# A change to a kernel

A Trainium2 kernel in raw Bass. Each change is traced through the code before it is run; then its result is given, and at the end why.

## The inputs

From the reference program:

~~~python
D_MODEL = 1024
BATCH = 1
SEQ = 512
DEPTH = 1
HEAD_DIM = 128
DN_HEADS = D_MODEL // 256
DN_WIDTH = DN_HEADS * HEAD_DIM
CONV_WIDTH = 4
CHUNK = 64
SWA_GROUPS = ((128, 1), (512, 4), (2048, 16))
N_GROUPS = 3
SWA_HEADS = D_MODEL // 256
SWA_WIDTH = SWA_HEADS * HEAD_DIM
ROPE_DIM = HEAD_DIM // 4
ROPE_THETA = 500000.0
N_BRANCHES = 2
EPS = 1e-6
NEG_INF = -1e30
IN_SIZES = (3 * DN_WIDTH, DN_WIDTH, DN_HEADS, DN_HEADS,
            N_GROUPS * SWA_WIDTH, N_GROUPS * SWA_WIDTH, N_GROUPS * SWA_WIDTH, SWA_WIDTH,
            N_BRANCHES * D_MODEL)
IN_COLS = sum(IN_SIZES)
DEPTH_2 = 2
N_MEM = 256
GRID_W = 64
Q_BLOCK = 128
NEG_INF_2 = -1e30
D_FF = 2816
MLA_HEADS = 8
MLA_Q_LORA = 256
MLA_KV_LORA = 128
MLA_NOPE = 64
MLA_ROPE = 32
MLA_QK = MLA_NOPE + MLA_ROPE
MLA_V = 64
ROPE_THETA_2 = 10000.0
SWA_HEADS_2 = 4
SWA_KV_HEADS = 2
SWA_GROUP = SWA_HEADS_2 // SWA_KV_HEADS
SWA_DH = 64
SWA_WINDOW = 128
NA_HEADS = 4
NA_DH = 64
NA_KR = 8
NA_KC = 16
MEM_HEADS = 4
def setup_inputs(seed=0):
    out = dict(first_inputs(seed))
    for name, value in second_inputs(seed + 1).items():
        if name != "x":
            out[name + "_2"] = value
    return out
def setup_inputs(seed=0):
    import zlib
    import numpy as np
    out = dict(_drawn_inputs(seed))
    spreads = {}
    factors = {'norm_w': 3.901,
     'dn_dt_bias': 8.0,
     'dn_norm_w': 5.719,
     'q_norm_w': 8.0,
     'k_norm_w': 8.0,
     'ffn1_norm_2': 4.515,
     'mla_q_norm_2': 6.844,
     'mla_kv_norm_2': 3.129,
     'mla_q_gain_2': 6.515,
     'mla_k_gain_2': 6.236,
     'swa_q_gain_2': 8.0,
     'swa_k_gain_2': 8.0,
     'swa_sink_2': 6.525,
     'na_q_gain_2': 8.0,
     'na_k_gain_2': 8.0,
     'mem_norm_x_2': 8.0,
     'mem_norm_m_2': 8.0,
     'mem_q_gain_2': 8.0,
     'mem_k_gain_2': 8.0,
     'ffn2_norm_2': 7.004}
    for name, (base, spread) in spreads.items():
        noise = np.random.default_rng([zlib.crc32(name.encode()), seed]).standard_normal(out[name].shape)
        drawn = base * np.exp(spread * noise) if base else spread * noise
        out[name] = __import__('jax').numpy.asarray(drawn.astype(out[name].dtype))
    for name, factor in factors.items():
        out[name] = (out[name] * factor).astype(out[name].dtype)
    return out
~~~

## The kernel

This version passes the check below. Parts that the changes do not touch are left out, as marked.

~~~python
import itertools
from contextlib import ExitStack, contextmanager
import numpy as np
import concourse.bass as bass
from concourse import mybir
F32 = mybir.dt.float32
F32R = mybir.dt.float32r
ALU = mybir.AluOpType
ACT = mybir.ActivationFunctionType
AX = mybir.AxisListType
P = 128
T = 512
TT = T // P
D = 1024
KT = D // P
EPS = 1e-6
# ... lines 17 to 20 left out
HD = 128
NH = 4
# ... lines 23 to 25 left out
NG = 3
# ... lines 27 to 34 left out
DH = 64
# ... lines 36 to 47 left out
    def ready(self, s, k=1):
        self.count.setdefault((s.name, "ready"), self.credit.get(s.name, 0))
        return self._next((s.name, "ready"), k)
    def passed(self, s, value):
        self.count[(s.name, "ready")] = value
    def free(self, s, k=1):
        return self._next((s.name, "free"), k)
    @contextmanager
    def loop(self, engine, n, ready=(), free=()):
        per = {(s.name, "ready"): k for s, k in ready} | {(s.name, "free"): k for s, k in free}
        for s, _ in ready:
            self.count.setdefault((s.name, "ready"), self.credit.get(s.name, 0))
        before = {k: self.count.get(k, 0) for k in per}
        with engine.Fori(0, n) as turn:
            self.turn, self.per = turn, per
            yield turn
            self.turn, self.per = None, {}
        for k, moved in per.items():
            assert self.count.get(k, 0) - before[k] == moved, (k, self.count.get(k, 0) - before[k], moved)
            self.count[k] = before[k] + n * moved
# ... lines 68 to 89 left out
    def __init__(self, nc, sc, banks, xT, ones, own_h=True, slot=SLOT):
        self.nc, self.banks, self.xT, self.ones = nc, banks, xT, ones
# ... lines 92 to 96 left out
        self.sq = sc.sb("squares", 2, T)
        self.rstd = sc.sb("rstd", T)
        self.w_full = [sc.sem(f"w_full{i}") for i in range(RING)]
        self.strip_done = sc.sem("strip_done", RING)
# ... lines 101 to 106 left out
        self.squared = sc.sem("squared")
# ... lines 108 to 124 left out
def norm_pool(e, seen, sh, src, width=T, wait_x=True, first=False, also=None):
# ... lines 126 to 137 left out
        sq = sh.tile_sq[:, k % 2, 0:width]
# ... lines 139 to 143 left out
def norm_pe(e, seen, sh, width=T):
# ... lines 145 to 159 left out
def norm_act(e, seen, sh, width=T, rstd=None):
# ... lines 161 to 167 left out
def norm_dve(e, seen, sh, src, out, gain, done, width=T, tiles=KT):
# ... lines 169 to 209 left out
        self.w_hi_done = sc.sem("w_hi_done")
        self.w_lo_done = sc.sem("w_lo_done")
# ... lines 212 to 225 left out
        self.w_hi_done = sc.sem("w_hi_done")
        self.w_lo_done = sc.sem("w_lo_done")
# ... lines 228 to 231 left out
def split_strip_act(e, seen, sh, hv, at, width):
    e.wait_ge(sh.w_full[at % RING], seen.ready(sh.w_full[at % RING], 16))
    e.copy(hv.high(at)[:, 0:width], sh.ring[:, at % RING, 0:width]).then_inc(hv.w_hi_done, 1)
def split_strip_dve(e, seen, sh, hv, at, width):
    e.wait_ge(hv.w_hi_done, seen.ready(hv.w_hi_done))
    e.tensor_tensor(hv.low(at)[:, 0:width], sh.ring[:, at % RING, 0:width],
                    hv.high(at)[:, 0:width].bitcast(F32), ALU.subtract).then_inc(hv.w_lo_done, 1)
# ... lines 239 to 245 left out
def halves_here(e, seen, sh, hv, at, mixed=False):
# ... lines 247 to 258 left out
def ffn_pe(e, seen, sh, hv, at, more_norm=None):
# ... lines 260 to 302 left out
def h_high_act(e, sh, gain, done, hi, k, x_written=None):
# ... lines 304 to 306 left out
def h_low_dve(e, seen, sh, hv, gain, k, hi=None, lo=None):
# ... lines 308 to 312 left out
def ffn_act(e, seen, sh, hv, at, next_width=None, next_gain=None, x_before=2, norm=None, next_square=None):
# ... lines 314 to 356 left out
def ffn_dve(e, seen, sh, hv, at, next_width=None, next_gain=None, norm=None, residual=None):
# ... lines 358 to 407 left out
    def __init__(self, sc, sq=None, tmp=None, sum_banks=(2, 3)):
        self.sum_banks = sum_banks
        self.g = sc.sb("gained", 2, T)
        self.sq = sc.sb("job_squares", 2, T) if sq is None else sq
        self.rs = sc.sb("job_rstd", 2, T)
        self.tmp = sc.sb("rope_tmp", T) if tmp is None else tmp
        self.squared = sc.sem("job_squared")
        self.gained = sc.sem("job_gained", 2)
        self.summed = sc.sem("job_summed", 2)
        self.lned = sc.sem("job_lned")
        self.rstd = sc.sem("job_rstd_done", len(sum_banks))
        self.roped = sc.sem("job_roped")
        self.done = sc.sem("job_done", 2)
def jobs_pe_steps(e, seen, sh, jb, at, jobs, hv=None, mixed=False, early=(), sum_banks=None):
    banks = sh.banks
# ... lines 423 to 457 left out
def jobs_pe(e, seen, sh, jb, at, jobs, hv=None, mixed=False):
# ... lines 459 to 461 left out
def jobs_act_steps(e, seen, sh, jb, jobs, hv=None, at=0, early=(), sum_banks=None):
# ... lines 463 to 488 left out
def jobs_act(e, seen, sh, jb, jobs, hv=None, at=0):
    for _ in jobs_act_steps(e, seen, sh, jb, jobs, hv, at):
        pass
def jobs_dve_steps(e, seen, sh, jb, jobs, hv=None, at=0, count_strips=False, early=()):
# ... lines 493 to 547 left out
def jobs_dve(e, seen, sh, jb, jobs, hv=None, at=0):
    for _ in jobs_dve_steps(e, seen, sh, jb, jobs, hv, at):
        pass
def jobs_loop(sh, jb, at, jobs, hv=None):
# ... lines 552 to 596 left out
    banks = sh.banks
# ... lines 598 to 602 left out
        for q, k, nk, bias in units[u]["segs"]:
# ... lines 604 to 656 left out
def attn_act_steps(e, seen, sh, at_, units):
    banks = sh.banks
    seg = [0]
    chunk = [0]
    def exps(u):
# ... lines 662 to 664 left out
        src = at_.sc[:, u % 2, 0:nk] if unit["segs"][0][3] is not None else \
# ... lines 666 to 670 left out
        if unit.get("sink") is not None and unit["last"]:
            e.activation(at_.es[:, s - TT + 1:s + 1], at_.nm[:, s - TT + 1:s + 1], ACT.Exp,
                         bias=unit["sink"]).then_inc(at_.sunk, 1)
# ... lines 674 to 694 left out
def attn_dve_steps(e, seen, sh, at_, units, finish):
    banks = sh.banks
    seg = [0]
    def maxima(u):
# ... lines 699 to 701 left out
        if unit["segs"][0][3] is not None:
# ... lines 703 to 724 left out
            src = at_.sc[:, u % 2, 0:nk]
        else:
            e.wait_ge(at_.scored, seen.ready(at_.scored))
            src = banks[at_.sb_[seg[0] % len(at_.sb_)]][:, 0:nk]
# ... lines 729 to 767 left out
def attn_loop(at_, units, n_store, sinks=0):
# ... lines 769 to 771 left out
    bias = units[0]["segs"][0][3] is not None
# ... lines 773 to 804 left out
def layers_program(nc, banks, xT, const, A, out, stored):
    credit = {}
    with ExitStack() as ctx:
        sc = Scope(nc, ctx, "L", credit)
        c = lambda name: const[:, CONSTS[name][0]:CONSTS[name][0] + CONSTS[name][1]]
        ones, ones64, ident = c("ones"), c("ones64"), c("ident")
        sh = Shared(nc, sc, banks, xT, ones, own_h=False)
        with ExitStack() as ffn_memory:
            hv = Halves(sc, ffn_memory, sh.ring_lo)
        jb = Jobs(sc, hv.tmp, hv.up, (2,))
# ... lines 815 to 850 left out
        v_done = sc.sem("v_done")
# ... lines 852 to 880 left out
        def k_parts(n_strips, ks, cols, src, width=T):
# ... lines 882 to 894 left out
        def plan(layer):
# ... lines 896 to 898 left out
            for h in range(MLA_HEADS):
                tile = 2 * (h % 4)
                mix_jobs.append(dict(parts=[[(0, cq[:, 0, :]), (P, cq[:, 1, :])]], rows=(0, P), width=T,
                                     ones=(ones, QK2), scale=1.0 / QK2, gain=scaled_qg[:, layer, 0:1], rope="own", cos_sin=cs2,
# ... lines 903 to 909 left out
            pair = dict(split=False, rows=(0, P), ones=(ones64, P), scale=1.0 / DH)
# ... lines 911 to 913 left out
            for i in range(4):
                mix_jobs.append(q_job(i, scaled_qg[:, layer, 1 + i // 2:2 + i // 2], h_parts, grid=i >= 2, number=jobs_before + 1 + len(mix_jobs),
                                      zeros=[(qk[DH:P, 2 * i, :], padded), (odd_q[i][0:DH, :], padded)]))
                mix_jobs.append(dict(pair, parts=h_parts, halves=True, width=T, gain=g("swak" if i < 2 else "nak"),
                                     by=sh.rstd, dest=(qk[:, 2 * i + 1, :], P), grid=i >= 2,
                                     number=jobs_before + 1 + len(mix_jobs)))
# ... lines 920 to 928 left out
            def units(kind):
                out = []
                for h in range(MLA_HEADS if kind == "mla" else 4):
                    for t in range(TT):
                        tok = slice(t * P, (t + 1) * P)
                        k0, k1, bias, slot = 0, TT, None, h % 4 * TT + t
                        if kind == "mla":
# ... lines 936 to 938 left out
                            needs = [(jb.done, jobs_before + 2 * h + 2)] + (
                                [(v_done, layer * (2 * TT + 2) + 2 * TT)] if h == 0 else [])
                        else:
# ... lines 942 to 944 left out
                            needs = [(jb.done, jobs_before + 2 * MLA_HEADS + tile + 2), (padded, layer * 8 + tile + 2)]
                        if kind in ("swa", "na"):
                            k0, k1 = max(0, t - 1), min(TT, t + 2)
                        if kind == "swa":
# ... lines 949 to 951 left out
                            bias = swa_bias[:, h, base:base + (k1 - k0) * P]
                        if kind == "na":
                            v = lambda kt, h=h: v_sna[:, kt, h * DH + P:(h + 1) * DH + P]
                            base = (0, 2 * P, 2 * P, 5 * P)[t]
                            bias = na_bias[:, h, base:base + (k1 - k0) * P]
                        if kind == "mem":
                            k1 = NMEM // P
                            v = lambda kt, h=h: v_mem[:, kt, h * DH:(h + 1) * DH]
                            needs = [(jb.done, jobs_before + 2 * MLA_HEADS + 8 + 3 + h // 2)]
                        out.append(dict(segs=[(q, k[:, k0 * P:k1 * P], (k1 - k0) * P, bias)],
                                        vs=[v(kt) for kt in range(k0, k1)], slot=slot, dv=DH,
                                        out=(h // 2 % 2, (h % 2 * TT + t) * DH), first=(h % 2 == 0 and t == 0),
                                        needs=needs if t == 0 and (h % 2 == 0 or kind == "mla") else [],
# ... lines 965 to 989 left out
        with nc.Block() as block:
# ... lines 991 to 1158 left out
            def _(e):
# ... lines 1160 to 1166 left out
                for layer in range(LAYERS):
# ... lines 1168 to 1176 left out
                    def raw_square(k):
                        if k > 0:
                            e.wait_ge(raw_read, seen.free(raw_read))
                        e.activation(sh.sq[:, k % 2, :] if k else raw_sum, xT[:, k, :], ACT.Square,
                                     scale=g("block")[:, k:k + 1]).then_inc(raw_sq, 1)
# ... lines 1182 to 1203 left out
                    def latent_rstd(n, bank, dst):
                        e.wait_ge(sh.sum_mm, seen.ready(sh.sum_mm, n))
                        e.activation(dst[:, :], banks[bank][:, :], ACT.Ln, scale=1.0 / (n * P),
                                     bias=EPS).then_inc(sh.ln_done, 1)
# ... lines 1208 to 1450 left out
            def _(e):
# ... lines 1452 to 1460 left out
                for layer in range(LAYERS):
                    if layer == 0:
                        norm_pool(e, seen, sh, xT, wait_x=False, first=True)
# ... lines 1464 to 1481 left out
CONSTS2 = {}
_n = 0
for _name, _w in (("cos", T), ("sin", T), ("win", NG * T)):
# ... lines 1485 to 1517 stand in the diff
    pe, act, dve = [], [], []
    for t in range(TT):
        dve += [("gU", t), ("bI", t), ("mask", t)]
    for t in range(TT):
        pe += [("gc_rows", t), ("beta_rows", t)]
        dve += [("expo", t)]
        act += [("decay", t), ("exp_gc", t)]
    for t in range(TT):
        pe.append(("kk", t))
        dve += [("kk_decay", t), ("LT", t)]
    for t in range(TT):
        pe += [("qk", t), ("k_tok", t), ("v_tok", t)]
        dve += [("aT", t), ("qe", t), ("kbe", t), ("kd", t), ("vb", t)]
    for lv in range(LEVELS):
        for i in range(TT + 1):
            if i < TT:
                pe.append(("E", lv, i))
                dve.append(("CT", lv, i))
            if i > 0 and lv > 0:
                act.append(("E", lv, i - 1))
                if lv < LEVELS - 1:
                    pe.append(("X", lv, i - 1))
# ... lines 1540 to 1552 left out
def delta_last_reader(name):
    what, rest = name[0], name[1:]
# ... lines 1555 to 1561 left out
V_FIRST = 1 + 16 + 4
def block1_program(nc, banks, xT, x_lo, const, A):
    credit = {}
    with ExitStack() as ctx:
        sc = Scope(nc, ctx, "B", credit)
        c = lambda name: const[:, CONSTS[name][0]:CONSTS[name][0] + CONSTS[name][1]]
        ones, ident = c("ones"), c("ident")
        sh = Shared(nc, sc, banks, xT, ones, slot=KT * P)
        jb = Jobs(sc)
        zs = sc.sb("silu_z", 2 * NH, T)
        val_first = sc.sb("first_values", TT, NH * HD)
        hv = Halves1(sc, sh.ring_lo)
# ... lines 1574 to 1592 left out
        dn, at = place(0, 12, T)
        dn_v, dn_q, dn_k = dn[:, 0:4, :], dn[:, 4:8, :], dn[:, 8:12, :]
        aT, at = place(at, TT, 512)
        LT, at = place(at, TT, 512)
        Dm, at = place(at, TT, 512)
        DT, at = place(at, TT, 512)
        egc, at = place(at, TT, 512)
        kbe, at = place(at, TT, 512)
        kd, at = place(at, TT, 512)
        vb, at = place(at, TT, 512)
        gU, at = place(at, 2, 512)
        bI, at = place(at, 2, 512)
        vnew, state = jb.g, jb.sq
        ba_rows = jb.tmp[0:8, :]
        val, at = place(4 * T, TT, (NG - 1) * 512)
        qk, at = place(at, 12, T)
# ... lines 1609 to 1612 left out
        o_tok, at = place(at, TT, 512)
# ... lines 1614 to 1630 left out
        gn_dve = sc.sem("gate_numbers_dve")
        gn_pe = sc.sem("gate_numbers_pe")
        tap = sc.sem("conv_tap")
        conv_done = sc.sem("conv_done", 3)
        conv_act = sc.sem("conv_silu", 3)
        z_done = sc.sem("z_done", 1)
        pe_s = sc.sem("delta_pe")
        act_s = sc.sem("delta_act")
        dve_s = sc.sem("delta_dve")
# ... lines 1640 to 1642 left out
        v_done = sc.sem("v_done")
# ... lines 1644 to 1658 left out
        renorm_qk = [dict(src=dn[:, 4 + i, :], scale=1.0, factor=HD ** -0.5 if i < 4 else 1.0) for i in range(8)]
        renorm_o = [dict(src=dn[:, i, :], scale=1.0 / HD, factor=g("o")) for i in range(4)]
        sw_jobs = []
        for h in range(NH):
            for gi in range(NG):
                for r in range(2):
                    sw_jobs.append(dict(halves=True, rows=(0, P), width=T, ones=(ones, P), scale=1.0 / HD,
                                        parts=[[(k * P, (sh.h_hi[:, k, :], x_lo[:, k, :])) for k in range(KT)]],
                                        gain=(qg if r == 0 else g("k"))[:, gi:gi + 1], rope="blocks",
# ... lines 1668 to 1673 stand in the diff
                segs, vs = [], []
                for gi in range(NG):
                    k0 = max(0, t - 1) if gi == 0 else 0
                    j = (h % 2 * NG + gi) * 2
                    nk = (t + 1 - k0) * P
                    j0 = (k0 - t + 3) * P
                    segs.append((qk[:, j, t * P:(t + 1) * P], qk[:, j + 1, k0 * P:(t + 1) * P], nk,
                                 win[:, gi, j0:j0 + nk]))
                    v, c0 = (val, (gi - 1) * NH * HD) if gi else (val_first, 0)
                    vs += [v[:, kt, h * HD + c0:(h + 1) * HD + c0] for kt in range(k0, t + 1)]
                sw_units.append(dict(segs=segs, vs=vs, slot=h % 2 * TT + t, dv=HD, out=(0, t * HD), first=(t == 0),
                                     needs=[(jb.done, 2 + 8 + 4 + 6 * (h + 1))] if t == 0 else []))
# ... lines 1686 to 1693 left out
        number = {"pe": {n: i + 1 for i, n in enumerate(pe_order)},
                  "act": {n: i + 1 for i, n in enumerate(act_order)},
                  "dve": {n: i + 1 for i, n in enumerate(dve_order)}}
        sem_of = {"pe": pe_s, "act": act_s, "dve": dve_s}
        def step_wait(e, engine, *name):
            e.wait_ge(sem_of[engine], number[engine][name])
        tok = lambda t: slice(t * P, (t + 1) * P)
        hd = lambda h: slice(h * P, (h + 1) * P)
        with nc.Block() as block:
# ... lines 1703 to 1739 left out
            def _(e):
# ... lines 1741 to 1760 left out
                with seen.loop(e, NH, ready=[(hv.w_lo_done, 4)], free=[(conv_done, 3), (z_done, 1)]):
                    for i in range(4):
                        free = conv_done if i < 3 else z_done
# ... lines 1764 to 1767 left out
                                           k == 0, k == KT - 1)
                        mm.then_inc(sh.strip_done, 1)
                at += 16
                e.wait_ge(gn_dve, 5)
# ... lines 1772 to 1782 stand in the diff
                    cols = slice(k * 512, (k + 1) * 512)
                    return three_mm(e, bank[:, :], sh.h_hi[:, kk, tok(t)], x_lo[:, kk, tok(t)],
                                    hv.high(s)[:, cols], hv.low(s)[:, cols], start, stop)
                def attention_z(n, piece):
                    if piece == 0 and n >= 2:
                        e.wait_ge(z_done, 1 + NH + n - 1)
                    if piece == 0:
                        halves_here(e, seen, sh, hv, z_at + n)
                    for k in (2 * piece, 2 * piece + 1):
                        mm = halves_mm(e, banks[6 + n % 2][:, :], hv, z_at + n, k, sh.h_hi[:, k, :], x_lo[:, k, :],
# ... lines 1793 to 1798 stand in the diff
                            e.wait_ge(z_done, 1 + NH + 3 + t)
                        else:
                            e.wait_ge(v_done, t - 1)
                    for i in (2 * half, 2 * half + 1):
                        if t == 0:
                            halves_here(e, seen, sh, hv, v_at + i)
                        for k in range(2):
                            mm = values_mm(e, banks[6 + t % 2], v_at + i, 2 * i + k, k, t, i == 0 and k == 0,
# ... lines 1807 to 1811 left out
                done = [0]
                def bank_for(*name):
                    i = done[0]
                    assert pe_order[i] == name, (pe_order[i], name)
                    done[0] += 1
                    if bank_before[i] is not None:
                        engine, reader = delta_last_reader(pe_order[bank_before[i]])
                        step_wait(e, engine, *reader)
                    return banks[bank_no[i]]
                for t in range(TT):
                    for what, src, need in (("gc_rows", gU, "gU"), ("beta_rows", bI, "bI")):
                        bank = bank_for(what, t)
                        step_wait(e, "dve", need, t)
                        e.matmul(bank[:, :], ones, src[:, t % 2, :], start=True, stop=True).then_inc(pe_s, 1)
                def keys_times(what, t, b):
                    bank = bank_for(what, t)
# ... lines 1828 to 1833 stand in the diff
                    keys_times("qk", t, dn_q)
                    for what, a in (("k_tok", dn_k), ("v_tok", dn_v)):
                        bank = bank_for(what, t)
# ... lines 1837 to 1846 stand in the diff
                            if lv:
                                step_wait(e, "dve", "DT", lv - 1, i)
                            for h in range(NH):
                                mm = e.matmul(bank[:, hd(h)], gU[:, i % 2, hd(h)],
                                              Dm[:, i, hd(h)] if lv else ident, start=True, stop=True)
                            mm.then_inc(pe_s, 1)
                        if i > 0 and lv > 0:
                            t = i - 1
                            if lv < LEVELS - 1:
                                bank = bank_for("X", lv, t)
                                step_wait(e, "act", "E", lv, t)
# ... lines 1858 to 1862 left out
                            step_wait(e, "act", "E", lv, t)
# ... lines 1864 to 1875 left out
                for ck in range(T // CHUNK):
# ... lines 1877 to 1879 left out
                    if ck:
                        step_wait(e, "dve", "S", ck - 1)
                    step_wait(e, "act", "w", t)
# ... lines 1883 to 1888 left out
                    step_wait(e, "dve", "vn", ck)
# ... lines 1890 to 1895 left out
                        e.matmul(bank[:, cols], state[:, ck % 2, hd(h)], dn_q[:, h, ck * CHUNK:(ck + 1) * CHUNK],
                                 start=True, stop=False)
                        mm = e.matmul(bank[:, cols], vnew[R, ck % 2, hd(h)], aT[R, t, h * P + r:h * P + r + CHUNK],
                                      start=False, stop=True)
# ... lines 1900 to 1918 stand in the diff
                e.wait_ge(at_.o_done, 1 + NH)
                at += 24
                for f in range(NH):
# ... lines 1922 to 1925 left out
                with seen.loop(e, KT // 2, ready=[(hv.w_lo_done, 8)], free=[(merged_done, 2)]):
# ... lines 1927 to 1950 left out
            def _(e):
# ... lines 1952 to 1972 left out
                e.copy(ba_rows[:, :], banks[5][0:8, :]).then_inc(ba_copied, 1)
# ... lines 1974 to 1979 left out
                e.activation(num(BETA), num(T0), ACT.Exp, scale=-1.0).then_inc(gn_act, 1)
                e.wait_ge(gn_dve, 1)
                e.activation(num(T2), num(T2), ACT.Exp).then_inc(gn_act, 1)
                e.wait_ge(gn_act, 3)
                e.activation(num(T2), num(T2), ACT.Ln, bias=1.0).then_inc(gn_act, 1)
                e.activation(num(T3), g("a_log"), ACT.Exp).then_inc(gn_act, 1)
                with seen.loop(e, NH, ready=[(sh.strip_done, 4), (conv_done, 3)] + [(s, 16) for s in sh.w_full]) as it:
                    for i in range(4):
                        e.wait_ge(sh.strip_done, seen.ready(sh.strip_done))
                        split_strip_act(e, seen, sh, hv, 1 + i + 2, KT * P)
                        if i > 0:
                            e.wait_ge(conv_done, seen.ready(conv_done))
                            e.activation(dn[:, it + (4, 8, 0)[i - 1], :], jb_conv(jb, i - 1),
                                         ACT.Silu).then_inc(conv_act, 1)
                    e.activation(zs[:, it, :], banks[3][:, :], ACT.Silu).then_inc(z_done, 1)
                table()
                e.wait_ge(gn_pe, 2)
# ... lines 1997 to 2003 stand in the diff
                    if done[0]:
                        e.wait_ge(act_s, done[0])
                    done[0] += 1
                for t in range(TT):
                    step("decay", t)
                    step_wait(e, "dve", "expo", t)
                    e.activation(Dm[:, t, :], Dm[:, t, :], ACT.Exp).then_inc(act_s, 1)
                    step("exp_gc", t)
                    e.activation(egc[:, t, :], banks[bank_no[number["pe"][("gc_rows", t)] - 1]][:, :],
                                 ACT.Exp).then_inc(act_s, 1)
                def bank_of(*name):
                    step_wait(e, "pe", *name)
                    return banks[bank_no[number["pe"][name] - 1]]
                for lv in range(1, LEVELS):
                    for t in range(TT):
                        step("E", lv, t)
                        if t >= 2:
                            step_wait(e, "pe", "XT", lv, t - 2)
                        elif lv > 1:
                            step_wait(e, "pe", "XT", lv - 1, t + 2)
                        bank = bank_of("E", lv, t)
                        e.copy(bI[:, t % 2, :], bank[:, :]).then_inc(act_s, 1)
                    if lv <= 4:
                        n = lv - 1
                        e.wait_ge(sh.strip_done, seen.ready(sh.strip_done))
                        e.activation(zs[:, NH + n, :], banks[6 + n % 2][:, :], ACT.Silu).then_inc(z_done, 1)
                        split_strip_act(e, seen, sh, hv, V_FIRST - 2 + n, KT * P)
                step_wait(e, "dve", "DT", LEVELS - 1, TT - 1)
# ... lines 2032 to 2034 left out
                for t in range(TT):
                    for what, dst in (("u", Dm), ("w", LT)):
                        step(what, t)
                        bank = bank_of(what, t)
                        e.copy(dst[:, t, :], bank[:, :]).then_inc(act_s, 1)
                for ck in range(T // CHUNK):
                    tile = ck // 2
                    step("o", ck)
                    bank = bank_of("o", ck)
                    e.copy(dn_v[:, :, ck * CHUNK:(ck + 1) * CHUNK],
                           bank[:, 0:NH * CHUNK].rearrange("p (h i) -> p h i", h=NH)).then_inc(act_s, 1)
                    if ck % 2:
                        if tile < TT - 1:
# ... lines 2048 to 2064 stand in the diff
                    e.copy(dn_hi[:, f, :], dn_v[:, f, :]).then_inc(branch_up, 1)
                for f in range(NH):
                    e.wait_ge(oT_done, f + 1)
                    e.copy(swa_hi[:, f, :], o_swaT[:, f, :]).then_inc(branch_up, 1)
                with seen.loop(e, KT // 2, ready=[(sh.strip_done, 8), (merged_sum, 2)] + [(s, 32) for s in sh.w_full],
                               free=[(merged_done, 2)]) as it:
                    for j in range(2):
                        e.wait_ge(merged_done, seen.free(merged_done))
                        for i, buf in enumerate((jb.g, jb.sq, None, None)):
# ... lines 2074 to 2078 left out
                        e.copy(merged_hi[:, it * 2 + j, :], jb.rs[:, 0, :]).then_inc(merged_up, 1)
# ... lines 2080 to 2083 left out
            def _(e):
# ... lines 2085 to 2087 left out
                e.sem_inc(jb.done, 2)
# ... lines 2089 to 2122 left out
                e.wait_ge(gn_dve, 4)
                e.scalar_tensor_tensor(out=num(GATE), in0=num(T2), scalar=-1.0, in1=num(T3), op0=ALU.mult,
                                       op1=ALU.mult).then_inc(gn_dve, 1)
                seen.ready(sh.strip_done)
                seen.ready(tap, 3)
                with seen.loop(e, NH, ready=[(sh.strip_done, 4), (tap, 9), (hv.w_hi_done, 4)],
                               free=[(conv_act, 3)]) as it:
                    for i in range(3):
# ... lines 2131 to 2135 left out
                        for lag in range(1, CONV):
                            e.wait_ge(tap, seen.ready(tap))
                            x = e.scalar_tensor_tensor(out=acc[:, lag:T], in0=ps[:, 0:T - lag],
                                                       scalar=cw(CONV - 1 - lag), in1=acc[:, lag:T],
                                                       op0=ALU.mult, op1=ALU.add)
                            x.then_inc(tap if lag < CONV - 1 else conv_done, 1)
                        split_strip_dve(e, seen, sh, hv, 1 + i + 2, KT * P)
                    seen.ready(sh.strip_done)
                    split_strip_dve(e, seen, sh, hv, 1 + 3 + 2, KT * P)
                seen.ready(sh.strip_done, 4)
                e.wait_ge(gn_act, 7)
# ... lines 2147 to 2153 stand in the diff
                def step(*name):
                    assert dve_order[done[0]] == name, (dve_order[done[0]], name)
                    if done[0]:
                        e.wait_ge(dve_s, done[0])
                    done[0] += 1
                def bank_of(*name):
                    step_wait(e, "pe", *name)
                    return banks[bank_no[number["pe"][name] - 1]]
                v3 = lambda ap: ap.rearrange("p (h i) -> p h i", h=NH)
                over = lambda ap: ap.unsqueeze(1).to_broadcast([P, NH, P])
                per = lambda i, t: spread(ab[:, i, t * NH:(t + 1) * NH], P)
                for t in range(TT):
                    step("gU", t)
                    if t >= 2:
                        step_wait(e, "pe", "gc_rows", t - 2)
                    e.tensor_tensor(v3(gU[:, t % 2, :]), over(k1("upper")), per(GATE, t), ALU.mult).then_inc(dve_s, 1)
                    step("bI", t)
                    if t >= 2:
                        step_wait(e, "pe", "beta_rows", t - 2)
                    e.tensor_tensor(v3(bI[:, t % 2, :]), over(ident), per(BETA, t), ALU.mult).then_inc(dve_s, 1)
                    step("mask", t)
                    e.tensor_tensor(v3(Dm[:, t, :]), over(k1("causal")), per(NGC, t), ALU.add).then_inc(dve_s, 1)
                for t in range(TT):
                    step("expo", t)
                    bank = bank_of("gc_rows", t)
                    e.tensor_tensor(Dm[:, t, :], bank[:, :], Dm[:, t, :], ALU.add).then_inc(dve_s, 1)
                for t in range(TT):
                    step("kk_decay", t)
                    step_wait(e, "act", "exp_gc", t)
                    bank = bank_of("kk", t)
                    e.tensor_tensor(LT[:, t, :], bank[:, :], Dm[:, t, :], ALU.mult).then_inc(dve_s, 1)
                    step("LT", t)
                    bank = bank_of("beta_rows", t)
                    e.tensor_tensor(LT[:, t, :], bank[:, :], LT[:, t, :], ALU.mult).then_inc(dve_s, 1)
                for t in range(TT):
                    step("aT", t)
                    bank = bank_of("qk", t)
                    e.tensor_tensor(aT[:, t, :], bank[:, :], Dm[:, t, :], ALU.mult).then_inc(dve_s, 1)
                    step("qe", t)
                    e.tensor_tensor(dn_q[:, :, tok(t)], dn_q[:, :, tok(t)], v3(egc[:, t, :]),
                                    ALU.mult).then_inc(dve_s, 1)
                    for what, bank_name, dst, n in (("kbe", "k_tok", kbe, BEGC), ("kd", "k_tok", kd, EGR),
                                                    ("vb", "v_tok", vb, BETA)):
                        step(what, t)
                        bank = bank_of(bank_name, t)
                        e.tensor_tensor(v3(dst[:, t, :]), v3(bank[:, :]), per(n, t), ALU.mult).then_inc(dve_s, 1)
                levels = k1("levels").rearrange("p (l i) -> p l i", l=LEVELS)
                for lv in range(LEVELS):
                    for i in range(TT + 1):
                        if i < TT:
                            step("CT", lv, i)
                            if i >= 2:
                                step_wait(e, "pe", "E", lv, i - 2)
                            elif lv:
                                step_wait(e, "pe", "E", lv - 1, i + 2)
                            e.tensor_tensor(v3(gU[:, i % 2, :]), v3(LT[:, i, :]), over(levels[:, lv, :]),
                                            ALU.mult).then_inc(dve_s, 1)
# ... lines 2211 to 2237 left out
                for ck in range(T // CHUNK):
# ... lines 2239 to 2241 left out
                    step_wait(e, "act", "u", t)
                    if ck >= 2:
                        step_wait(e, "pe", "o", ck - 2)
                    bank = bank_of("vn", ck)
                    e.tensor_tensor(vnew[R, ck % 2, :], Dm[R, t, :], bank[R, :], ALU.subtract).then_inc(dve_s, 1)
                    step("S", ck)
                    bank = bank_of("ks", ck)
                    if ck:
                        step_wait(e, "pe", "o", ck - 1)
                    for h in range(NH):
                        x = e.scalar_tensor_tensor(
                            out=state[:, (ck + 1) % 2, hd(h)], in0=state[:, ck % 2, hd(h)],
                            scalar=egc[:, t, h * P + r + CHUNK - 1:h * P + r + CHUNK], in1=bank[:, hd(h)],
                            op0=ALU.mult, op1=ALU.add)
                    x.then_inc(dve_s, 1)
# ... lines 2257 to 2269 stand in the diff
                e.wait_ge(scaled, 1)
                e.wait_ge(tables2, 16)
                take_turns(sw_turns, job=jobs_dve_steps(e, seen, sh, jb, sw_jobs, hv, V_FIRST + 12, True, sw_first),
                           unit=attn_dve_steps(e, seen, sh, at_, sw_units, sw_stores))
# ... lines 2274 to 2319 left out
def layout2(a):
# ... lines 2321 to 2333 left out
    sq, skk, sv = swa[..., :256], swa[..., 256:384], swa[..., 384:]
# ... lines 2335 to 2337 left out
    kk = np.concatenate([skk[..., :64], skk[..., :64], skk[..., 64:], skk[..., 64:]], -1)
# ... lines 2339 to 2374 left out
def layout1(a):
    w = a["w_in"][0]
    o = np.cumsum([0, 1536, 512, 4, 4, 1536, 1536, 1536, 512, 2048])
    qkv, z, b, al, sq, sk, sv, sz, gates = (w[:, o[i]:o[i + 1]] for i in range(9))
# ... lines 2379 to 2432 left out
    for lv in range(6):
# ... lines 2434 to 2440 left out
        banks = psum_banks(nc, ctx)
# ... lines 2442 to 2460 left out
~~~

## The check

Each version is built for the chip and then run in the instruction-level simulator with its race detector on. The run must end, and the outputs must be finite and agree with the reference within bounds. A version can fail by a data race, a semaphore race, a deadlock, NaN or inf, wrong values, a read of memory that it has not written, or a refusal by the build. The simulator fills memory that was never written with NaN and refuses most reads of bytes that still belong to an earlier tile. The race detector takes semaphore waits and drains, with what follows from them, as order. Queue order serves between TensorE's matmuls and transposes, except in the row-tile case below; on another engine it does not order a compute instruction's write after an earlier compute instruction's read, whatever the distance. It also counts as data races, when nothing orders them, two engines on one PSUM bank and 32-partition quadrant, reads included; two matmuls from different row tiles of one tiling mode into one bank and quadrant; and two Pool instructions in which different Q7 cores both read or both write the same 16 partitions, the cores being counted from each operand's start partition. A wait on an engine's compute instruction covers its earlier compute instructions. Most reads of SBUF or PSUM bytes last written under another tensor's name are refused, padding included.

## Change 1, to the kernel above

~~~diff
--- before.py
+++ after.py
@@ -1485,33 +1485,28 @@
     CONSTS2[_name] = (_n, _w)
     _n += _w
 LEVELS = 6
-def renorm_act(e, seen, sh, jb, items):
-    for j in range(len(items) + 1):
-        if j < len(items):
-            e.wait_ge(jb.summed, seen.free(jb.summed))
-            e.activation(sh.sq[:, j % 2, :], items[j]["src"], ACT.Square).then_inc(jb.squared, 1)
-        if j > 0:
-            b = (j - 1) % 2
-            e.wait_ge(jb.summed, seen.ready(jb.summed))
-            e.wait_ge(jb.done, seen.free(jb.done))
-            e.activation(jb.rs[:, b, :], sh.banks[2 + b][:, :], ACT.Ln, scale=items[j - 1]["scale"],
-                         bias=EPS).then_inc(jb.lned, 1)
-            e.wait_ge(jb.lned, seen.ready(jb.lned))
-            e.activation(jb.rs[:, b, :], jb.rs[:, b, :], ACT.Exp, scale=-0.5).then_inc(jb.rstd, 1)
-def renorm_pe(e, seen, sh, jb, items):
-    for j in range(len(items)):
-        e.wait_ge(jb.squared, seen.ready(jb.squared))
-        e.wait_ge(jb.rstd, seen.free(jb.rstd))
-        e.matmul(sh.banks[2 + j % 2][:, :], sh.ones[:, :], sh.sq[:, j % 2, :], start=True,
-                 stop=True).then_inc(jb.summed, 1)
-def renorm_dve(e, seen, sh, jb, items):
-    for j, item in enumerate(items):
-        e.wait_ge(jb.rstd, seen.ready(jb.rstd))
-        e.scalar_tensor_tensor(out=item["src"], in0=item["src"], scalar=item["factor"],
-                               in1=jb.rs[:, j % 2, :], op0=ALU.mult, op1=ALU.mult).then_inc(jb.done, 1)
+def renorm_square(e, seen, sh, jb, items, j):
+    e.wait_ge(jb.summed, seen.free(jb.summed))
+    e.activation(sh.sq[:, j % 2, :], items[j]["src"], ACT.Square).then_inc(jb.squared, 1)
+def renorm_root(e, seen, sh, jb, items, j):
+    e.wait_ge(jb.summed, seen.ready(jb.summed))
+    e.wait_ge(jb.done, seen.free(jb.done))
+    e.activation(jb.rs[:, j % 2, :], sh.banks[2 + j % 2][:, :], ACT.Ln, scale=items[j]["scale"],
+                 bias=EPS).then_inc(jb.lned, 1)
+    e.wait_ge(jb.lned, seen.ready(jb.lned))
+    e.activation(jb.rs[:, j % 2, :], jb.rs[:, j % 2, :], ACT.Exp, scale=-0.5).then_inc(jb.rstd, 1)
+def renorm_sum(e, seen, sh, jb, j):
+    e.wait_ge(jb.squared, seen.ready(jb.squared))
+    e.wait_ge(jb.rstd, seen.free(jb.rstd))
+    e.matmul(sh.banks[2 + j % 2][:, :], sh.ones[:, :], sh.sq[:, j % 2, :], start=True,
+             stop=True).then_inc(jb.summed, 1)
+def renorm_scale(e, seen, jb, item, j):
+    e.wait_ge(jb.rstd, seen.ready(jb.rstd))
+    e.scalar_tensor_tensor(out=item["src"], in0=item["src"], scalar=item["factor"],
+                           in1=jb.rs[:, j % 2, :], op0=ALU.mult, op1=ALU.mult).then_inc(jb.done, 1)
 def delta_banks(pe):
     first = pe.index(("E", 0, 0))
-    number = [i % 8 if i < first else (i - first) % 6 for i in range(len(pe))]
+    number = [(i - first) % 6 for i in range(len(pe))]
     before = [max((j for j in range(i) if number[j] == number[i]), default=None) for i in range(len(pe))]
     return number, before
 def delta_order():
@@ -1668,6 +1663,7 @@
                                         cos=k2("cos"), sin=k2("sin"),
                                         dest=(qk[:, (h % 2 * NG + gi) * 2 + r, :], P)))
         win = k2("win").rearrange("p (g j) -> p g j", g=NG)
+        sw_jobs[0]["needs"], sw_jobs[1]["needs"] = (v_done, 2 * TT + 1), (v_done, 3 * TT)
         sw_units, sw_stores = [], {}
         for h in range(NH):
             for t in range(TT):
@@ -1772,11 +1768,6 @@
                 e.wait_ge(tables, 16)
                 e.matmul(banks[7][:, 0:16], k1("upper"), num(GATE), start=True, stop=True).then_inc(gn_pe, 1)
                 e.matmul(banks[7][:, 16:32], k1("later"), num(GATE), start=True, stop=True).then_inc(gn_pe, 1)
-                e.wait_ge(z_done, 1 + NH)
-                e.wait_ge(conv_done, 3 + 3 * NH)
-                renorm_pe(e, seen, sh, jb, renorm_qk)
-                e.wait_ge(jb.done, 2 + 8)
-                e.wait_ge(gn_dve, 7)
                 z_at, v_at = at, at + 4
                 assert v_at == V_FIRST
                 def values_mm(e, bank, s, kk, k, t, start, stop):
@@ -1793,6 +1784,17 @@
                                        k == 0, k == KT - 1)
                     if piece == 3:
                         mm.then_inc(sh.strip_done, 1)
+                e.wait_ge(z_done, 1 + NH)
+                for piece in range(3):
+                    attention_z(0, piece)
+                e.wait_ge(conv_done, 3 + 3 * NH)
+                for j in range(8):
+                    renorm_sum(e, seen, sh, jb, j)
+                    if j == 3:
+                        attention_z(0, 3)
+                e.wait_ge(jb.done, 2 + 8)
+                e.wait_ge(gn_dve, 7)
+                attention_z(1, 0)
                 def first_values(t, half):
                     if half == 0:
                         if t < 2:
@@ -1828,6 +1830,7 @@
                     for h in range(NH):
                         mm = e.matmul(bank[:, hd(h)], dn_k[:, h, tok(t)], b[:, h, tok(t)], start=True, stop=True)
                     mm.then_inc(pe_s, 1)
+                attention_z(1, 1)
                 for t in range(TT):
                     keys_times("kk", t, dn_k)
                 for t in range(TT):
@@ -1837,10 +1840,12 @@
                         for h in range(NH):
                             mm = e.transpose(bank[:, hd(h)], a[:, h, tok(t)], ident)
                         mm.then_inc(pe_s, 1)
+                attention_z(1, 2)
+                attention_z(1, 3)
                 for lv in range(LEVELS):
                     for i in range(TT + 1):
-                        if 1 <= lv <= 4 and i < 4:
-                            attention_z(lv - 1, i)
+                        if lv in (2, 3) and i < 4:
+                            attention_z(lv, i)
                         if i < TT:
                             bank = bank_for("E", lv, i)
                             step_wait(e, "dve", "CT", lv, i)
@@ -1900,19 +1905,22 @@
                     mm.then_inc(pe_s, 1)
                 step_wait(e, "act", "o", T // CHUNK - 1)
                 step_wait(e, "dve", "S", T // CHUNK - 1)
-                renorm_pe(e, seen, sh, jb, renorm_o)
                 at += 8
                 e.wait_ge(v_done, seen.ready(v_done, TT))
-                with seen.loop(e, NG - 1, ready=[(hv.w_lo_done, 4), (v_done, TT)]):
+                for it in range(NG - 1):
+                    if it:
+                        e.wait_ge(jb.rstd, 2 + 8 + 4)
                     for i in range(4):
                         halves_here(e, seen, sh, hv, at + i)
                         for k in range(2):
                             for t in range(TT):
-                                mm = values_mm(e, banks[4 + t], at + i, 2 * i + k, k, t, i == 0 and k == 0,
+                                mm = values_mm(e, banks[4 - 4 * it + t], at + i, 2 * i + k, k, t, i == 0 and k == 0,
                                                i == 3 and k == 1)
                         mm.then_inc(sh.strip_done, 1)
-                    e.wait_ge(v_done, seen.ready(v_done, TT))
-                at += 8
+                        if it == 0:
+                            for j in ((0, 1), (2,), (3,), ())[i]:
+                                renorm_sum(e, seen, sh, jb, j)
+                    at += 4
                 e.wait_ge(jb.done, 2 + 8 + 4)
                 take_turns(sw_turns, job=jobs_pe_steps(e, seen, sh, jb, at, sw_jobs, hv, False, sw_first, (2,)),
                            unit=attn_pe_steps(e, seen, sh, at_, sw_units, ident))
@@ -1997,7 +2005,11 @@
                 e.activation(num(EGC), banks[7][:, 0:16], ACT.Exp).then_inc(gn_act, 1)
                 e.activation(num(EGR), banks[7][:, 16:32], ACT.Exp).then_inc(gn_act, 1)
                 e.wait_ge(conv_act, 3 + 3 * NH)
-                renorm_act(e, seen, sh, jb, renorm_qk)
+                for j in range(9):
+                    if j < 8:
+                        renorm_square(e, seen, sh, jb, renorm_qk, j)
+                    if j > 0:
+                        renorm_root(e, seen, sh, jb, renorm_qk, j - 1)
                 done = [0]
                 def step(*name):
                     assert act_order[done[0]] == name, (act_order[done[0]], name)
@@ -2048,17 +2060,24 @@
                             e.wait_ge(v_mm, tile + 1)
                         else:
                             e.wait_ge(sh.strip_done, seen.ready(sh.strip_done, 4))
-                            for i in range(2):
-                                split_strip_act(e, seen, sh, hv, V_FIRST + 4 + i, KT * P)
+                            split_strip_act(e, seen, sh, hv, V_FIRST + 4, KT * P)
                         e.copy(val_first[:, tile, :], banks[6 + tile % 2][:, :]).then_inc(v_done, 1)
+                split_strip_act(e, seen, sh, hv, V_FIRST + 5, KT * P)
                 e.wait_ge(act_s, len(act_order))
-                renorm_act(e, seen, sh, jb, renorm_o)
-                with seen.loop(e, NG - 1, ready=[(sh.strip_done, 4)] + [(s, 16) for s in sh.w_full]) as it:
+                renorm_square(e, seen, sh, jb, renorm_o, 0)
+                renorm_square(e, seen, sh, jb, renorm_o, 1)
+                for it in range(NG - 1):
                     for i in range(4):
                         e.wait_ge(sh.strip_done, seen.ready(sh.strip_done))
-                        split_strip_act(e, seen, sh, hv, V_FIRST + 4 + i + 2, KT * P)
+                        split_strip_act(e, seen, sh, hv, V_FIRST + 4 + 4 * it + i + 2, KT * P)
+                        if it == 0 and i == 0:
+                            for j in range(2):
+                                renorm_root(e, seen, sh, jb, renorm_o, j)
+                                renorm_square(e, seen, sh, jb, renorm_o, 2 + j)
+                        if it == 0 and i in (1, 2):
+                            renorm_root(e, seen, sh, jb, renorm_o, i + 1)
                     for t in range(TT):
-                        e.copy(val[:, t, bass.ds(it * 512, 512)], banks[4 + t][:, :]).then_inc(v_done, 1)
+                        e.copy(val[:, t, it * 512:(it + 1) * 512], banks[4 - 4 * it + t][:, :]).then_inc(v_done, 1)
                 take_turns(sw_turns, job=jobs_act_steps(e, seen, sh, jb, sw_jobs, hv, V_FIRST + 12, sw_first, (2,)),
                            unit=attn_act_steps(e, seen, sh, at_, sw_units))
                 for f in range(NH):
@@ -2147,7 +2166,8 @@
                 e.wait_ge(tables, 16)
                 e.tensor_scalar(num(NGC), banks[7][:, 0:16], -1.0, None, ALU.mult).then_inc(gn_dve, 1)
                 e.tensor_tensor(num(BEGC), num(BETA), num(EGC), ALU.mult).then_inc(gn_dve, 1)
-                renorm_dve(e, seen, sh, jb, renorm_qk)
+                for j in range(8):
+                    renorm_scale(e, seen, jb, renorm_qk[j], j)
                 e.wait_ge(gn_dve, 7)
                 e.wait_ge(jb.done, 2 + 8)
                 done = [0]
@@ -2257,13 +2277,15 @@
                 for i in range(2):
                     split_strip_dve(e, seen, sh, hv, V_FIRST + 4 + i, KT * P)
                 e.wait_ge(dve_s, len(dve_order))
-                renorm_dve(e, seen, sh, jb, renorm_o)
+                for i in range(4):
+                    split_strip_dve(e, seen, sh, hv, V_FIRST + 4 + i + 2, KT * P)
+                    for j in ((0, 1), (2,), (3,), ())[i]:
+                        renorm_scale(e, seen, jb, renorm_o[j], j)
                 e.wait_ge(jb.done, 2 + 8 + 4)
                 for h in range(NH):
                     e.tensor_tensor(dn_v[:, h, :], dn_v[:, h, :], zs[:, h, :], ALU.mult).then_inc(gated, 1)
-                with seen.loop(e, NG - 1, ready=[(hv.w_hi_done, 4)]):
-                    for i in range(4):
-                        split_strip_dve(e, seen, sh, hv, V_FIRST + 4 + i + 2, KT * P)
+                for i in range(4):
+                    split_strip_dve(e, seen, sh, hv, V_FIRST + 8 + i + 2, KT * P)
                 seen.ready(sh.strip_done, 12)
                 seen.free(jb.done, 12)
                 seen.ready(jb.squared, 12)
~~~

### Trace

1. The hunks in order.
 - `renorm_act/pe/dve` are split into `renorm_square`, `renorm_root`, `renorm_sum` and `renorm_scale`. They touch `sh.sq`, `jb.rs`, banks 2 and 3, and the `jb` semaphores.
 - `delta_banks` numbers every PE step `(i - first) % 6`; before, steps ahead of `first` used `i % 8`.
 - `sw_jobs[0]` and `[1]` gain `needs` on `v_done`, 9 and 12.
 - On PE the query and key renorm is interleaved with `attention_z(0, ...)`, and `attention_z(1, ...)` moves among the early delta steps (banks 6 and 7). Levels 2 and 3 keep `attention_z(2)` and `(3)`.
 - The late value loops are unrolled, with banks 4..7 and then 0..3, and the output renorm is interleaved. ACT and DVE get matching orders.

2. Renorm helpers, with 8 items. ACT does square 0, then square 1, root 0, square 2, root 1, up to root 7 at j = 8. The old body did square j then root j-1, so the order is the same. PE does sums 0..7 and DVE does scales 0..7. The buffer index `j % 2` equals the old `b = (j - 1) % 2` for item j-1. All of these are existing operations on the same operands. This split is equivalent.

3. First early strip: does `attention_z(0, 0..2)` before the renorm find its strip split? `z_at` is 17, since `V_FIRST` is 21 and `v_at = at + 4`. The ACT loop splits `1 + i + 2` over four trips of four, which reaches strips 3..18, so strips 17 and 18 are split by ACT and by DVE's `split_strip_dve(e, seen, sh, hv, 1 + 3 + 2, KT * P)` on the last trip. `attention_z(0)` and `attention_z(1)` need exactly 17 and 18. Neither waits for a split that comes later.

4. Bank 7: is it free for `attention_z(1, 0)`? It held the two gate matmuls. Its readers are ACT's `EGC` and `EGR` and DVE's `NGC`. PE has passed `e.wait_ge(gn_dve, 7)`. The `gn_dve` count reaches 5 at GATE, 6 at `NGC` and 7 at `BEGC`, and DVE earlier waited `e.wait_ge(gn_act, 7)`. The printed wait for `gn_act` 3 after the `T2` exponential makes Ln 4, `T3` 5, `EGC` 6 and `EGR` 7. All three readers are behind the wait.

5. `delta_banks` next, with its indices made concrete. `delta_order` appends to `pe`: gc_rows 0, beta_rows 0, gc_rows 1, beta_rows 1, gc_rows 2, beta_rows 2, gc_rows 3, beta_rows 3 (indices 0..7). Then come kk 0..3 (8..11) and qk, k_tok, v_tok for four tiles (12..23), so `("E", 0, 0)` is at 24 and `first` = 24. Then `(i - 24) % 6` equals `i % 6`:
 - gc_rows 0..3 take banks 0, 2, 4, 0.
 - beta_rows 0..3 take banks 1, 3, 5, 1.
 - kk 0..3 take banks 2, 3, 4, 5.
 So `before[6]` = 0 and `before[7]` = 1. Under the old `i % 8` the first eight had no predecessor.

6. Index 6, gc_rows 3 in bank 0: who last reads gc_rows 0? DVE's `expo` 0 reads it and then ACT's `exp_gc` 0 reads it again. `bank_for` steps to the value from `delta_last_reader`, whose body is partly left out; the later reader printed is `exp_gc` 0. For `exp_gc` 0, ACT needs `decay` 0, which needs `expo` 0. That needs gc_rows 0 (index 0) and the DVE steps gU, bI and mask for t = 0..3. The gU step at t = 3 waits gc_rows 1 (index 2), and bI at t = 3 waits beta_rows 1 (index 3). All are below index 6, so gc_rows 3 proceeds.

7. Index 7, beta_rows 3 in bank 1: which step must finish with beta_rows 0? The printed reader is DVE's
 `step("LT", t)` / `bank = bank_of("beta_rows", t)` / `e.tensor_tensor(LT[:, t, :], bank[:, :], LT[:, t, :], ALU.mult)`.
 So the correct last reader is LT 0 on DVE. The wait is `step_wait(e, engine, *reader)` on PE, ahead of the matmul of beta_rows 3.

8. Can LT 0 complete while PE holds at index 7? DVE's order is twelve steps gU/bI/mask, then expo 0..3, then kk_decay 0, LT 0. By number these are 1..12, 13..16, 17 and 18. Expo 3 needs gc_rows 3 (PE number 7), which has been issued. Step 17 runs `bank = bank_of("kk", t)` with t = 0, which waits `pe_s` ≥ 9. PE number 9 is kk 0, issued by `keys_times("kk", t, dn_k)` after the whole gc/beta loop and after `attention_z(1, 1)`. PE stands at number 8, needing `dve_s` ≥ 18, and `pe_s` is at 7. DVE stands at step 17, needing `pe_s` ≥ 9, with `dve_s` at 16.

9. Is there any way out of that circle? `pe_s` increments come only from PE's delta matmuls, in program order, and `dve_s` increments come from DVE's steps in order. The `attention_z` pieces add to `strip_done`, not to `pe_s`. The assertion `pe_order[i] == name` holds PE to the listed order, so kk 0 cannot come before beta_rows 3. If the unseen function returned an earlier DVE step, the matmul would overwrite bank 1 before LT 0 reads it. The passing kernel needed the beta_rows 0 entry too, since kk 1 (old bank 1) replaced it, and there the wait on LT 0 was satisfiable because kk 0 precedes kk 1. The entry therefore has to cover LT 0, and the new numbering puts that wait before kk 0.

10. Does anything fail before this point? `attention_z(0)` writes bank 6, and the renorm sums write banks 2 and 3 as before. PE waits `z_done` 1+NH and `conv_done` 3+3*NH before the sums. Delta banks 0 to 5 start after `jb.done` 10, which follows the renorm roots reading banks 2 and 3. No earlier race appears in the printed lines.

11. Later places, briefly.
 - `attention_z(2)` at level 2 needs strip 19, which ACT splits after level 1 once `strip_done` allows.
 - The late values of trip 1 go to banks 0..3 after `jb.rstd` reaches 14, so the root reads of banks 2 and 3 are finished.
 - The `needs` of `sw_jobs` are consumed in left-out lines and cannot be judged.
 None of these is reached.

12. Weighing. The circle beta_rows 3 → LT 0 → kk_decay 0 → kk 0 → (PE queue) beta_rows 3 depends on no timing and occurs on every schedule. The forecast is that PE and DVE wait on each other and ACT stalls behind them. A race on bank 1 would take its place only if the left-out reader table named a step too early, which the passing version argues against.

Verdict before the run: it deadlocks (chance of passing: 3 in 100).

### Result

The version deadlocked.

~~~text
DeadlockException: Deadlock detected!
simulate(): machine quiescent with 7 timeline(s) still parked — deadlock:
  Core 0: PE waits for DVE, DVE waits for PE.
  The program has branches, so an instruction said to be still to come may never run.
  Core 0: PE is stuck at I-599 (EventSemaphore, just before kernel.py:1827): B_delta_dve (Sem159) is 16 and must be >= 18. DVE I-4375 (TensorTensor, kernel.py:2204) would add 1, but DVE is stuck at it; 111 more instructions would add to it.
  Core 0: DVE is stuck at I-4375 (TensorTensor, kernel.py:2204): B_delta_pe (Sem157) is 7 and must be >= 9. PE I-600 (Matmult, kernel.py:1827) would add 1, but comes 1 instruction after I-599, where PE is stuck; 108 more instructions would add to it.
  Core 0: PL is stuck at I-5512 (EventSemaphore): barrier_Pool_Activation_PE_DVE_SP_gather (Sem96) is 0 and must be >= 4. SP I-5509 (Drain, just after kernel.py:119) would add 1, but comes 97 instructions after I-114, where SP is stuck; 7 more instructions would add to it.
  Core 0: ACT is stuck at I-3401 (TensorCopy, kernel.py:2037): B_delta_pe (Sem157) is 7 and must be >= 29. PE I-600 (Matmult, kernel.py:1827) would add 1, but comes 1 instruction after I-599, where PE is stuck; 108 more instructions would add to it.
  Core 0: SP is stuck at I-114 (DMACopy, kernel.py:119): B_strip_done (Sem105) is 22 and must be >= 23. PE I-698 (Matmult, kernel.py:242) would add 1, but comes 83 instructions after I-599, where PE is stuck; 54 more instructions would add to it.
~~~

## Trying a fix

Step 8 found it: PE holds at `B_delta_dve` 16 of 18 (`LT` 0), DVE at `B_delta_pe` 7 of 9 (kk 0). The `% 6` numbering sets it off. With DVE's steps as they are, a repair must keep beta_rows 0 until kk 0 is issued; banks 6 and 7 stay with `attention_z`.

~~~diff
--- before.py
+++ after.py
@@ -1507,5 +1507,5 @@
 def delta_banks(pe):
     first = pe.index(("E", 0, 0))
-    number = [(i - first) % 6 for i in range(len(pe))]
+    number = [0, 1, 2, 3, 4, 5, 0, 2, 4, 0, 1, 3] + [(i - first) % 6 for i in range(12, len(pe))]
     before = [max((j for j in range(i) if number[j] == number[i]), default=None) for i in range(len(pe))]
     return number, before
~~~

gc_rows 3, beta_rows 3, kk 0 and kk 1 now follow gc_rows 0 to 3, whose `exp_gc` readers need no kk. kk 2 and kk 3 wait for `LT` 0 and 1, after kk 0 and kk 1 are issued. Later steps replace only issued tiles with reachable readers. The risk is what the first fault hid: the `needs` of `sw_jobs` and DVE's strip splits lie in left-out lines. The closed circle outweighs it. Chance of passing: 84 in 100.

The patched version passed the check.

The run confirms that the circle is gone and that no second fault showed; it was not run on a chip. The patch cures the fault without changing the order of steps and keeps the other hunks of the change. It gives up the general formula: its twelve fixed banks fit only this `delta_order`, so a change to that order needs them redone. The other hunks were passed together, so none is proven alone. The try's account of the waits names `exp_gc` as the last reader of the gc_rows steps, which rests on the left-out body of `delta_last_reader`. Its sentence on the risk is too broad: the `needs` of `sw_jobs` are assigned in a printed line and only their use is left out, and of DVE's strip splits those for the late values are printed.

## Why change 1 failed

An engine issues its stream in order, and a semaphore wait blocks what follows; a bank may be reused early only if its last reader needs nothing queued behind the wait. The rule comes from the code. Before the change `i % 8` gave beta_rows 0's bank to kk 1, after kk 0. A chip would hang too: the Trainium skill's page on debugging hangs lists unsatisfiable semaphore waits as a cause.

The trace in hindsight. The forecast before the first run was right. Steps 7 and 8 decided it.

Step 1 is false in "Levels 2 and 3 keep `attention_z(2)` and `(3)`": the old `attention_z(lv - 1, i)` ran 1 and 2 at those levels, and 2 and 3 at levels 3 and 4. Step 3 is false in naming the `1 + 3 + 2` call for both strips: on DVE's last trip the printed `split_strip_dve(e, seen, sh, hv, 1 + i + 2, KT * P)` with i = 2 splits strip 17, and `1 + 3 + 2` splits only strip 18; both are still split in time.

Steps 6, 7 and 9 rested on the left-out body of `delta_last_reader`; the value that PE demanded is that of LT 0, which settles the reader of beta_rows 0. Step 11 left the `needs` lines open; the patched version keeps them, so the simulator accepted them there.

To carry over. When a change alters which PSUM banks the steps take, or the order of the steps, list each step's new predecessor in its bank and check that the predecessor's last reader needs no step which the same engine issues later.
